# A change to a kernel

A Trainium2 kernel in raw Bass. Each change is traced through the code before it is run; then its result is given, and at the end why.

## The inputs

From the reference program:

~~~python
D_MODEL = 1024
BATCH = 1
SEQ = 256
DEPTH = 1
HEAD_DIM = 64
N_DIFF_HEADS = D_MODEL // 2 // (2 * HEAD_DIM)
DIFF_WIDTH = N_DIFF_HEADS * 2 * HEAD_DIM
N_DIL_HEADS = D_MODEL // 2 // HEAD_DIM
DIL_WIDTH = N_DIL_HEADS * HEAD_DIM
MIX_WIDTH = DIFF_WIDTH + DIL_WIDTH
DIL_PATTERNS = ((128, 1), (512, 4), (2048, 16))
N_BUCKETS = 32
REL_MAX_DIST = 1024
Q_BLOCK = 128
N_EXPERTS = 16
EC_K = 2
D_FF = 256 * ((8 * D_MODEL // 3 + 255) // 256)
NORM_EPS = 1e-6
SUBLN_EPS = 1e-5
NEG = -1e30
DEPTH_2 = 2
GRID_W = 64
CTX_LEN = 256
N_MIXERS = 3
ROPE_THETA = 10000.0
LN_EPS = 1e-5
RMS_EPS = 1e-6
D_FF_2 = 4 * D_MODEL
MLA_HEADS = 8
MLA_Q_RANK = 512
MLA_KV_RANK = 256
MLA_NOPE = 128
MLA_ROPE = 64
MLA_V = 128
NA_HEADS = 16
NA_HEAD_DIM = D_MODEL // NA_HEADS
NA_WIN_ROWS = 8
NA_WIN_COLS = 16
GQA_HEAD_DIM = 128
GQA_Q_HEADS = D_MODEL // GQA_HEAD_DIM
GQA_KV_HEADS = GQA_Q_HEADS // 4
GQA_GROUP = GQA_Q_HEADS // GQA_KV_HEADS
_drawn_inputs = setup_inputs
def setup_inputs(seed=0):
    out = dict(first_inputs(seed))
    for name, value in second_inputs(seed + 1).items():
        if name != "x":
            out[name + "_2"] = value
    return out
def setup_inputs(seed=0):
    import zlib
    import numpy as np
    out = dict(_drawn_inputs(seed))
    spreads = {}
    factors = {'lam_q1': 3.134,
     'lam_q2': 8.0,
     'subln_g': 4.225,
     'norm2_g': 3.586,
     'norm_f_g': 2.85,
     'mla_q_norm_2': 8.0,
     'mla_kv_norm_2': 8.0,
     'na_b_qkv_2': 8.0,
     'na_rpb_2': 8.0}
    for name, (base, spread) in spreads.items():
        noise = np.random.default_rng([zlib.crc32(name.encode()), seed]).standard_normal(out[name].shape)
        drawn = base * np.exp(spread * noise) if base else spread * noise
        out[name] = __import__('jax').numpy.asarray(drawn.astype(out[name].dtype))
    for name, factor in factors.items():
        out[name] = (out[name] * factor).astype(out[name].dtype)
    return out
~~~

## The kernel

This version passes the check below. Parts that the changes do not touch are left out, as marked.

~~~python
from contextlib import ExitStack
import numpy as np
import concourse.bass as bass
from concourse import mybir
F32 = mybir.dt.float32
ALU = mybir.AluOpType
ACT = mybir.ActivationFunctionType
AX = mybir.AxisListType
P = 128
D = 1024
KC = D // P
S = 256
NT = S // P
HD = 64
DIFF_HEADS, DIL_HEADS = 4, 8
HALF_W = D // 2
N_IN = 3 * D
N_EXPERTS = 16
CAP = 2 * S // N_EXPERTS
D_FF = 2816
FCH = D_FF // P
D_FF2 = 4096
MLA_HEADS, Q_RANK, KV_RANK, NOPE, ROPE = 8, 512, 256, 128, 64
# ... lines 24 to 62 left out
class Steps:
    def __init__(self, sem, names):
        self.sem, self.names, self.done = sem, list(names), 0
    def __call__(self, name):
        assert self.names[self.done] == name, (self.names[self.done], name)
        self.done += 1
        return 1
    def at(self, name):
        return self.names.index(name) + 1
class Count:
    def __init__(self, sem):
        self.sem, self.n = sem, 0
# ... lines 75 to 78 left out
    def __init__(self, mms, evac, on, last_of=()):
        self.mms, self.evac, self.on, self.last_of = mms, evac, on, last_of
def build(nc, A):
    ctx = ExitStack()
    with nc.Block(no_gpsimd_drain=True) as block, ctx:
        def sem(name):
            return ctx.enter_context(nc.semaphore(name))
        def sb(name, shape, on=None):
            return (on or ctx).enter_context(nc.sbuf_tensor(name, [P] + list(shape), F32))
        ps = ctx.enter_context(nc.psum_tensor("ps", [P, 8, 512], F32))
# ... lines 89 to 93 left out
        small = sb("small", [64])
        zeros = sb("zeros", [P])
# ... lines 96 to 104 left out
        job_done = Count(sem("job_done"))
# ... lines 106 to 125 left out
        released = {}
# ... lines 127 to 135 left out
        class Loop:
# ... lines 137 to 146 left out
            def arrived(self, pe, m, i):
                pe.wait_ge(slot_loaded[(self.n0 + i) % SLOTS], m * (16 * len(self.srcs) // SLOTS) + arrival[self.n0 + i])
                return self.n0 + i
# ... lines 150 to 177 left out
        def feed(sp, limit=None):
            while fed[0] < len(pieces) and (limit is None or fed[0] < limit):
                n = fed[0]
                if pieces[n] is None or (n >= SLOTS and n - SLOTS not in released):
                    return
                if n >= SLOTS:
                    sp.wait_ge(*released[n - SLOTS])
# ... lines 185 to 190 left out
        def arrived(pe, n):
            pe.wait_ge(slot_loaded[n % SLOTS], arrival[n])
        class Run:
            def __init__(self, jobs, banks=(0, 1, 2, 3)):
                self.jobs, self.banks = jobs, banks
                self.base = job_done.take(len(jobs))
                self.pos, self.count = [], {"act": 0, "dve": 0}
                self.first = {"act": job_act.take(sum(j.on == "act" for j in jobs)),
                              "dve": job_dve.take(sum(j.on == "dve" for j in jobs))}
                for j in jobs:
                    self.count[j.on] += 1
                    self.pos.append(self.count[j.on])
            def out_of(self, eng, i):
                j = self.jobs[i]
                s = job_act if j.on == "act" else job_dve
                eng.wait_ge(s.sem, self.first[j.on] + self.pos[i])
            def finished(self, eng):
# ... lines 208 to 213 stand in the diff
                    if i >= len(self.banks):
                        self.out_of(pe, i - len(self.banks))
                    bank = ps[:, self.banks[i % len(self.banks)], :]
                    for k, ((rows, lo, hi), lhsT, rhs, start, stop, tr, piece) in enumerate(j.mms):
                        if each is not None:
                            each(i, k)
                        if piece is not None and piece not in seen:
                            arrived(pe, piece)
                            seen.add(piece)
                        if tr:
                            last = nc.tensor.transpose(bank[0:rows, lo:hi], lhsT, rhs)
                        else:
                            last = nc.tensor.matmul(bank[0:rows, lo:hi], lhsT, rhs, start=start, stop=stop)
                    last.then_inc(job_done.sem, 1)
                    for piece in j.last_of:
                        released[piece] = (job_done.sem, self.base + i + 1)
            def ev(self, eng, on, lo=0, hi=None):
                for i, j in list(enumerate(self.jobs))[lo:hi]:
                    if j.on == on:
                        eng.wait_ge(job_done.sem, self.base + i + 1)
                        s = job_act if on == "act" else job_dve
                        j.evac(ps[:, self.banks[i % len(self.banks)], :]).then_inc(s.sem, 1)
        class Pass(Run):
            def __init__(self, jobs, banks, per, used=None):
                super().__init__(jobs, banks)
                self.per, self.used = per, used
            def part(self, i):
                w = 512 // self.per
                return ps[:, self.banks[i // self.per], w * (i % self.per):w * (i % self.per) + w]
            def pe(self, pe, free=None, beside=None, lo=0, hi=None):
                depth = len(self.jobs[0].mms)
                for k in range(depth)[lo:hi]:
                    if beside is not None:
                        beside(k)
                    for i, j in enumerate(self.jobs):
                        if k == 0 and free is not None:
                            free(pe, i)
                        _, lhsT, rhs, _, _, _, piece = j.mms[k]
                        if i == 0:
                            arrived(pe, piece)
                        last = nc.tensor.matmul(self.part(i), lhsT, rhs, start=(k == 0 and i % self.per == 0),
                                                stop=(k == depth - 1), skip_group_check=True)
                        if k == depth - 1:
                            last.then_inc(job_done.sem, 1)
                    if self.used is not None:
                        if k < depth - 1:
                            last.then_inc(self.used, 1)
                            released[piece] = (self.used, k + 1)
                        else:
                            released[piece] = (job_done.sem, self.base + len(self.jobs))
            def ev(self, eng, on):
                for i, j in enumerate(self.jobs):
                    if j.on == on:
                        eng.wait_ge(job_done.sem, self.base + (i // self.per + 1) * self.per)
                        j.evac(self.part(i)).then_inc((job_act if on == "act" else job_dve).sem, 1)
        class Turned(Pass):
# ... lines 270 to 276 left out
            def pe_scaled(self, pe, diag):
                for c in range(KC):
# ... lines 279 to 281 left out
                    last.then_inc(job_done.sem, 1)
# ... lines 283 to 288 left out
            def pe(self, pe, normed):
                for t in range(NT):
                    normed(pe, t)
                    for c in range(KC):
                        last = nc.tensor.transpose(self.part(c)[:, t * P:t * P + P], self.y[:, t, c * P:(c + 1) * P], ident)
                        if t == NT - 1:
                            last.then_inc(job_done.sem, 1)
            def pe_together(self, pe):
                for c in range(KC):
                    for t in range(NT):
                        last = nc.tensor.transpose(self.part(c)[:, t * P:t * P + P], self.y[:, t, c * P:(c + 1) * P], ident)
                    last.then_inc(job_done.sem, 1)
        class TurnedProducts:
# ... lines 302 to 312 left out
            def pe(self, pe, rows_free):
                H, T, run_t = self.H, self.T, self.run_t
                for g in range(len(self.ids)):
                    arrived(pe, self.ids[g])
                    if g == 1:
                        rows_free(pe)
                    if g >= 4:
                        pe.wait_ge(self.combined, g - 3)
                    W, sums = self.weights(g)
                    bank = 2 * (g % 4)
                    products = [(0, 0, W["11"], H["11"]), (0, 1, W["12"], H["21"]), (1, 2, W["22"], T[4]), (0, 3, sums[3], T[3]),
                                (1, 0, sums[1], T[1]), (0, 2, sums[2], T[2]), (1, 1, sums[4], H["22"])]
                    turned = {4: 1, 3: 2, 5: 3, 2: 4}
                    for n in (0, 1, 6, 4, 3, 5, 2) if g == 0 else range(7):
                        b, at, lhs, rhs = products[n]
                        if g == 0 and n < 2:
                            for c in range(4 * n, 4 * n + 4):
                                run_t.out_of(pe, c)
                        if g == 0 and n in turned:
                            pe.wait_ge(self.turned_sums, turned[n])
                        if n == 3:
                            pe.wait_ge(self.weight_sums, 2 * g + 1)
                        if n == 6:
                            pe.wait_ge(self.weight_sums, 2 * g + 2)
                        for k in range(4):
                            last = nc.tensor.matmul(ps[:, bank + b, at * P:at * P + P], lhs[:, k, :], rhs[:, k, :],
                                                    start=(k == 0), stop=(k == 3), skip_group_check=True)
                    last.then_inc(self.done, 1)
                    released[self.ids[g]] = (self.done, g + 1)
# ... lines 342 to 357 left out
            def turn_sums(self, dve):
                H, T, run_t = self.H, self.T, self.run_t
# ... lines 360 to 412 left out
        def transposes(n, src, dst, scale=None, bias=None):
            jobs = []
            for c in range(n):
                mms = [((P, t * P, t * P + P), src(t, c), ident, True, True, True, None) for t in range(NT)]
                ev, on = turn(c, dst(c), scale and scale(c), bias and bias(c), S)
                jobs.append(Job(mms, ev, on))
            return jobs
        def vc(i):
            return vcol[:, i:i + 1]
        class Attention:
# ... lines 423 to 430 left out
            def finished(self, eng):
                eng.wait_ge(out_done.sem, self.b["o"] + len(self.units))
            def pe(self, pe):
                for _ in self.pe_units(pe):
                    pass
            def pe_units(self, pe):
# ... lines 437 to 454 left out
                def times_values(u):
                    nt, nk = self.units[u]["nt"], 4 // self.units[u]["nt"]
                    pe.wait_ge(probT_sb.sem, self.b["ts"] + u + 1)
                    if u >= 1:
                        pe.wait_ge(out_done.sem, self.b["o"] + u)
                    for t in range(nt):
                        for c in range(nk):
                            col = (c * nt + t) * P
                            v = self.units[u]["v"](c)
                            o = 256 * (u % 2) + t * P
                            last = nc.tensor.matmul(ps[:, self.bank + 3, o:o + v.shape[1]], self.probsT[:, u % 2, col:col + P],
                                                    v, start=(c == 0), stop=(c == nk - 1))
                    last.then_inc(pv_done.sem, 1)
# ... lines 468 to 498 left out
            def dve_units(self, dve, own, tally):
# ... lines 500 to 507 left out
                def results(u):
# ... lines 509 to 511 left out
                    for t in range(unit["nt"]):
# ... lines 513 to 515 left out
                        if unit.get("minus") is not None:
# ... lines 517 to 522 left out
                for u, unit in enumerate(self.units):
# ... lines 524 to 538 left out
                    if unit.get("minus") is not None:
# ... lines 540 to 546 left out
        class PairAttention:
            PROBS, TURNS = 3, 3
            def __init__(self, name, units, pairs, probs, probsT, evac):
                self.units, self.pairs, self.probs, self.probsT, self.evac = units, pairs, probs, probsT, evac
                self.per = len(units) // len(pairs)
                self.scored, self.top, self.exped, self.inverse, self.scaled, self.turned, self.copied, self.valued, self.out = \
                    (sem(f"{name}_{n}") for n in ("scored", "top", "exp", "inverse", "scaled", "turned", "copied",
                                                  "valued", "out"))
            def finished(self, eng):
                eng.wait_ge(self.out, len(self.pairs))
# ... lines 557 to 563 stand in the diff
                        pe.wait_ge(self.top, 2 * (u - 1))
                    for b, lo, hi, lhsT, rhs, start, stop in self.units[u]["scores"]:
                        last = nc.tensor.matmul(ps[:, 2 * (u % 2) + b, lo:hi], lhsT, rhs, start=start, stop=stop,
                                                skip_group_check=True)
                    last.then_inc(self.scored, 1)
                def turn_over(u):
                    for b in range(2):
                        i = 2 * u + b
                        pe.wait_ge(self.scaled, i + 1)
                        if i >= self.TURNS:
                            pe.wait_ge(self.copied, i - self.TURNS + 1)
                        for c in range(4):
                            last = nc.tensor.transpose(ps[:, 4 + i % self.TURNS, c * P:c * P + P],
                                                       self.probs[:, u % self.PROBS, b, c * P:c * P + P], ident)
                        last.then_inc(self.turned, 1)
                def times_values(j):
                    pe.wait_ge(self.copied, 2 * self.per * (j + 1))
                    if j >= 1:
                        pe.wait_ge(self.out, j)
                    for out, lhsT, rhs, start, stop in self.pairs[j]["values"](ps[:, 7, 256 * (j % 2):256 * (j % 2) + S],
# ... lines 584 to 598 stand in the diff
                j, t = divmod(u, self.per)
                if j >= 2:
                    act.wait_ge(self.valued, j - 1)
                src = ps[:, 4 + i % self.TURNS, :].rearrange("p (c q) -> p c q", c=4)
                dst = self.probsT[j % 2][:, b, :, t * P:t * P + P]
                return nc.scalar.activation(dst, src, ACT.Identity)
            def act(self, act):
                for u in range(len(self.units) + 1):
# ... lines 607 to 614 left out
                    if u >= 1:
                        for b in range(2):
                            self.copy(act, u - 1, b).then_inc(self.copied, 1)
            def dve(self, dve):
# ... lines 619 to 635 left out
                self.result(dve, len(self.pairs) - 1)
# ... lines 637 to 639 left out
        class HeadPairs:
            PROBS, TURNS = 3, 2
            def __init__(self, name, units, values, out, probs, probsT):
                self.units, self.values, self.out_tile, self.probs, self.probsT = units, values, out, probs, probsT
                self.pairs = len(units) // NT
                self.scored, self.top, self.exped, self.inverse, self.scaled, self.turned, self.copied, self.valued, self.out = \
                    (sem(f"{name}_{n}") for n in ("scored", "top", "exp", "inverse", "scaled", "turned", "copied",
                                                  "valued", "out"))
            def finished(self, eng):
                eng.wait_ge(self.out, self.pairs)
# ... lines 650 to 655 stand in the diff
                    if u >= 2:
                        pe.wait_ge(self.exped, 2 * (u - 1))
                    for b, lo, hi, lhsT, rhs, start, stop in self.units[u]:
                        last = nc.tensor.matmul(ps[:, 2 * (u % 2) + b, lo:hi], lhsT, rhs, start=start, stop=stop,
                                                skip_group_check=True)
                    last.then_inc(self.scored, 1)
                def turn_over(u):
                    for b in range(2):
                        i = 2 * u + b
                        pe.wait_ge(self.scaled, i + 1)
                        if i >= self.TURNS:
                            pe.wait_ge(self.copied, i - self.TURNS + 1)
# ... lines 668 to 671 left out
                def times_values(j):
                    pe.wait_ge(self.copied, 2 * NT * (j + 1))
                    if j >= 2:
                        pe.wait_ge(self.out, j - 1)
                    for b in range(2):
                        for c in range(4):
                            last = nc.tensor.matmul(ps[:, 6 + j % 2, S * b:S * b + S], self.values(2 * j + b, c),
                                                    self.probsT[j % 2][:, b, c, :], start=(c == 0), stop=(c == 3),
                                                    skip_group_check=True)
                    last.then_inc(self.valued, 1)
                scores(0)
                scores(1)
                for u in range(n):
                    turn_over(u)
                    if u >= NT and u % NT == 0:
# ... lines 687 to 693 stand in the diff
                        for b in range(2):
                            act.wait_ge(self.top, 2 * u + b + 1)
                            if u >= self.PROBS:
# ... lines 697 to 702 left out
                    if u >= 1:
                        j, t = divmod(u - 1, NT)
                        for b in range(2):
# ... lines 706 to 709 left out
                            nc.scalar.activation(self.probsT[j % 2][:, b, :, t * P:t * P + P],
                                                 ps[:, 4 + i % self.TURNS, :].rearrange("p (c q) -> p c q", c=4),
                                                 ACT.Identity).then_inc(self.copied, 1)
            def dve(self, dve):
# ... lines 714 to 733 left out
                result(self.pairs - 1)
        class FirstAttention:
            def __init__(self, units, probs, probsT, fill):
                self.units, self.probs, self.probsT, self.fill = units, probs, probsT, fill
                self.scored, self.top, self.exped, self.inverse, self.scaled, self.turned, self.copied, self.valued, self.out = \
                    (sem(f"a1_{n}") for n in ("scored", "top", "exp", "inverse", "scaled", "turned", "copied", "valued", "out"))
# ... lines 740 to 744 left out
            def finished(self, eng):
                eng.wait_ge(self.out, len(self.units))
# ... lines 747 to 749 left out
            def pe(self, pe):
                def scores(u):
# ... lines 752 to 754 left out
                    for t in range(NT):
                        for b in range(2):
                            rows = slice(HD * b, HD * b + HD)
# ... lines 758 to 760 left out
                def turn_over(u):
                    for b, i in enumerate(self.turns[u]):
                        pe.wait_ge(self.scaled, 4 * u + (4 if len(self.turns[u]) == 1 else 2 * b + 2))
                        if i >= 2:
                            pe.wait_ge(self.copied, i - 1)
# ... lines 766 to 771 left out
                def times_values(u):
                    pe.wait_ge(self.copied, self.turns[u][-1] + 1)
                    if u >= 2:
                        pe.wait_ge(self.out, u - 1)
                    for out, lhsT, rhs, start, stop in self.units[u]["values"](ps[:, 4 + u % 2, 0:S], self.probsT[u % 2]):
                        last = nc.tensor.matmul(out, lhsT, rhs, start=start, stop=stop, skip_group_check=True)
                    last.then_inc(self.valued, 1)
# ... lines 779 to 789 left out
            def act(self, act, between):
                n = len(self.units)
                for u in range(n + 1):
# ... lines 793 to 801 left out
                    if u >= 1:
                        for b, i in enumerate(self.turns[u - 1]):
# ... lines 804 to 806 left out
                            nc.scalar.activation(self.probsT[(u - 1) % 2][:, b, :, :].rearrange("p c q -> p (c q)"),
                                                 ps[:, 2 + i % 2, :], ACT.Identity).then_inc(self.copied, 1)
# ... lines 809 to 893 left out
        def ln_names():
            return [f"ln_{n}{t}" for t in range(NT) for n in ("var", "done")]
# ... lines 896 to 920 left out
        def ln_act(act, acts, dves, which=""):
            act.wait_ge(dves.sem, dves.at("ln_var" + which))
            nc.scalar.activation(small[:, 42:44], small[:, 40:42], ACT.Sqrt).then_inc(acts.sem, acts("ln_sd" + which))
# ... lines 924 to 930 left out
        def ada_piece(pe, layer, i, base, bank0, first=0, last_k=KC - 1):
# ... lines 932 to 939 left out
            released[n] = (ada_done.sem, base + i + 1)
        def ada_jobs(layer, half, rows):
            jobs = []
            for b in range(2):
                chunk = 24 * half + 12 * b
                mms = [((P, P * c, P * c + P), rows[:, b, P * c:P * c + P], ident, True, True, True, None) for c in range(3)]
                def ev(bank, chunk=chunk):
                    src = bank[:, 0:ADA_W].rearrange("p (c j s) -> p j c s", c=3, j=4)[:, :, :, 0:2]
                    dst = modc[:, layer, chunk:chunk + 12, :].rearrange("p (j c) s -> p j c s", c=3)
                    add = vcol[:, V_ADA + 48 * layer + chunk:V_ADA + 48 * layer + chunk + 12]\
                        .rearrange("p (j c o) -> p j c o", c=3, o=1).to_broadcast([P, 4, 3, 2])
                    return nc.vector.tensor_tensor(dst, src, add, ALU.add)
# ... lines 952 to 959 left out
        def plan_square(w, rows=3):
            where = {}
# ... lines 962 to 990 left out
        early = ExitStack()
# ... lines 992 to 1003 left out
        a1 = Steps(sem("p1_act"), ["sq0", "sd", "h1", "silu", "lam"])
        v1 = Steps(sem("p1_dve"), ["zeros", "var", "inv", "h0", "cols", "lamsum", "scp"])
# ... lines 1006 to 1013 left out
        run_v = Run(cjobs[0:1])
# ... lines 1015 to 1017 left out
        def projections():
            jobs = []
            cols = [0, 512, 1536, 2048]
            for n in range(16):
                lo = cols[n // 4] + (n % 4) * P
                mms = [((P, 0, S), slot(id_in[k], N_IN)[:, lo:lo + P], hT[:, k, :], k == 0, k == KC - 1, False, id_in[k])
# ... lines 1024 to 1027 left out
        def value_jobs():
            jobs = []
            for n, lo in enumerate((1024, 2560)):
                for t in range(NT):
                    mms = [((P, 0, 512), hT[:, k, t * P:(t + 1) * P], slot(id_in[k], N_IN)[:, lo:lo + 512],
# ... lines 1033 to 1041 left out
        def _(pe):
# ... lines 1043 to 1053 left out
            def free(pe, i):
                run_p.out_of(pe, 2 * i)
                run_p.out_of(pe, 2 * i + 1)
            def beside(k):
# ... lines 1058 to 1080 left out
        def _(act):
# ... lines 1082 to 1084 left out
            rows = [("ada_b_2", V_ADA, 96), ("norm1_g", V_N1, 8), ("norm2_g", V_N2, 8), ("c_2", V_C, 8),
# ... lines 1086 to 1097 left out
            act.wait_ge(v1.sem, v1.at("zeros"))
# ... lines 1099 to 1102 left out
            nc.scalar.activation(small[:, 0:NT], small[:, 0:NT], ACT.Sqrt).then_inc(a1.sem, a1("sd"))
            act.wait_ge(v1.sem, v1.at("inv"))
            nc.scalar.activation(h[:, 1, :], x[:, 1, :], ACT.Identity, scale=small[:, 1:2]).then_inc(a1.sem, a1("h1"))
# ... lines 1106 to 1118 left out
        def _(dve):
            nc.vector.memset(zeros[:, :], 0.0).then_inc(v1.sem, v1("zeros"))
# ... lines 1121 to 1154 left out
        units = []
# ... lines 1156 to 1210 left out
        def moe_piece(e, i):
# ... lines 1212 to 1216 left out
            rows = down_d[bass.ds(e * D_FF, D_FF), :].rearrange("(p c) f -> p c f", p=P)
# ... lines 1218 to 1242 left out
        LEAD, PAIRS = 6, GROUPS // 4
# ... lines 1244 to 1273 left out
        pairs = Loop(pair_srcs, PAIRS)
# ... lines 1275 to 1278 left out
        ids_x = {}
# ... lines 1280 to 1290 left out
        id_nao = plan_square(A["na_w_o_2"].rearrange("l (k p) f -> p (l k) f", p=P), 2)
# ... lines 1292 to 1295 left out
        GATES = ((0, 2), (0, 5), (1, 2), (1, 5))
        def store_gate(eng, n):
            layer, which = GATES[n]
# ... lines 1299 to 1329 left out
        def out_jobs():
            jobs = []
            for t in range(NT):
                for half in range(2):
                    mms = [((P, 0, 512), hT[:, k, t * P:(t + 1) * P], sq_at(id_out, k, 512 * half, 512 * half + 512),
# ... lines 1335 to 1339 left out
        def turned_jobs():
            jobs = []
            for t in range(NT):
                for b in range(2):
                    mms = [((P, c * P, c * P + P), h[:, t, (4 * b + c) * P:(4 * b + c + 1) * P], ident, True, True, True, None)
                           for c in range(4)]
                    dst = hT[:, 4 * b:4 * b + 4, t * P:(t + 1) * P]
                    def ev(bank, b=b, dst=dst):
                        src = bank.rearrange("p (c s) -> p c s", c=4)
                        return nc.vector.tensor_copy(dst, src) if b else nc.scalar.activation(dst, src, ACT.Identity)
# ... lines 1350 to 1550 left out
        def modulated(layer, which, s, dst, off=0):
# ... lines 1552 to 1554 left out
        def gate_jobs(layer, which, s, gB, on=None):
            jobs = []
            for half in range(2):
                mms = [((P, c * P, c * P + P), mod(layer, which, 4 * half + c, s).to_broadcast([P, P]), ident,
# ... lines 1559 to 1570 left out
        def square_jobs(oT, where, s, gB):
            jobs = []
            for t in range(NT):
                for half in range(2):
                    mms = [((P, 0, 512), oT[:, k, t * P:(t + 1) * P], sq_at(where, k, 512 * half, 512 * half + 512),
                            k == 0, k == KC - 1, False, where[k][0]) for k in range(KC)]
                    part = streams[s][:, t, 512 * half:512 * half + 512]
                    gate = gB[:, 512 * half:512 * half + 512]
                    jobs.append(Job(mms, lambda bank, part=part, gate=gate: gated(bank, part, gate), "dve",
                                    sorted({n for n, _ in where.values()}) if (t, half) == (1, 1) else ()))
            return jobs
        class LatentAttention:
            def __init__(self, s, ids, buf, banks):
                self.s, self.buf = s, buf
                name = f"mla{s}"
                hT, qT, cq, ckv, kpe, cqT, ckvT, qpe, qpeT = (buf[k] for k in
# ... lines 1587 to 1591 left out
                for t in range(NT):
                    mms = [((P, 0, Q_RANK), hT[:, k, t * P:(t + 1) * P],
# ... lines 1594 to 1598 left out
                for t in range(NT):
                    mms = [((P, 0, w), hT[:, k, t * P:(t + 1) * P], slot(ids["dkv"][0], KC * w)[:, k * w:(k + 1) * w],
# ... lines 1601 to 1623 left out
                for t in range(NT):
                    mms = [((P, 0, 512), cqT[:, k, t * P:(t + 1) * P], uq(k, 0, 0), k == 0, k == 3, False,
# ... lines 1626 to 1628 left out
                for hh in range(MLA_HEADS):
                    mms = [((P, 0, S), uq(k, hh * (NOPE + ROPE), NOPE), cqT[:, k, :], k == 0, k == 3, False,
# ... lines 1631 to 1640 left out
                for hh in range(MLA_HEADS):
                    mms = [((P, 0, S), slot(ids["ukv"][k], 2 * D)[:, 256 * hh:256 * hh + P], ckvT[:, k, :], k == 0, k == 1,
# ... lines 1643 to 1645 left out
                for t in range(NT):
                    for half in range(2):
                        def wv(k, half=half):
                            return slot(ids["ukv"][k], 2 * D).rearrange("p (h f) -> p h f", f=256)[:, 4 * half:4 * half + 4, P:256]
                        mms = [((P, 0, 512), ckvT[:, k, t * P:(t + 1) * P], wv(k), k == 0, k == 1, False, ids["ukv"][k])
# ... lines 1651 to 1655 left out
                self.a = Steps(sem(f"{name}_act"), rms_names(4) if s else ["sq0", "sq1", "sd_q", "sq2", "sq3", "sd_kv"])
                self.v = Steps(sem(f"{name}_dve"), ["var", "norms"] if s else ["var_q", "norm_q", "var_kv", "norms", "rope_q"])
                if s == 0:
                    units = []
                    for j in range(MLA_HEADS // 2):
                        for t in range(NT):
# ... lines 1662 to 1666 left out
                            for n, rot in enumerate((kpeTc, kpeT)):
                                for b in range(2):
                                    rows = slice(HD * b, HD * b + HD)
# ... lines 1670 to 1745 left out
            def tokens_act(self, act):
# ... lines 1747 to 1753 left out
                def root(i, after, name):
                    act.wait_ge(v.sem, v.at(after))
                    nc.scalar.activation(small[:, i:i + 2], small[:, i:i + 2], ACT.Sqrt).then_inc(a.sem, a(name))
# ... lines 1757 to 1832 left out
        buf = {"hT": hT, "qT": sb("c_qT", [KC, S], ex), "qpe": sb("c_qpe", [NT, 512], ex), "qpeT": sb("c_qpeT", [4, S], ex)}
# ... lines 1834 to 1843 left out
        gB = view(buf["qpe"], 1, D)[:, 0, :]
        m_relu, m_h1 = view(buf["qT"], 4, 512)[:, 0:2, :], view(buf["qT"], 4, 512)[:, 2:4, :]
        CB = (4, 5, 6, 7)
        run_ada1 = Run(ada_jobs(1, 0, rows0[:, 0:2, :]), (6, 7))
        lat = LatentAttention(1, ids_c, buf, CB)
# ... lines 1849 to 1859 left out
        def ctx_w(name, k, lo, n):
            piece = slot(ids_c[name + str(k // 2)], 2 * D)
            return piece[:, (k % 2) * D + lo:(k % 2) * D + lo + n]
        jobs = []
        for n in range(KC):
            mms = [((P, 0, S), ctx_w("nk", k, n * P, P), buf["hT"][:, k, :], k == 0, k == KC - 1, False, ids_c[f"nk{k // 2}"])
# ... lines 1866 to 1869 left out
        jobs = []
        for t in range(NT):
            for half in range(2):
                mms = [((P, 0, 512), buf["hT"][:, k, t * P:(t + 1) * P], ctx_w("nv", k, 512 * half, 512), k == 0, k == KC - 1,
                        False, ids_c[f"nv{k // 2}"]) for k in range(KC)]
                def ev(bank, t=t, half=half):
                    part = slice(512 * half, 512 * half + 512)
                    return nc.vector.tensor_tensor(cx[:, t, part], bank, vbc[:, part], ALU.add)
                jobs.append(Job(mms, ev, "dve"))
        run_nv = Pass(jobs, CB, 1, nv_used)
        ca = Steps(sem("ctx_act"), ["ln_sd", "ln_sd2"])
        cv = Steps(sem("ctx_dve"), ["ln_var", "ln_done", "ln_var2", "ln_done2"])
# ... lines 1882 to 1953 left out
        def expert_act(act, e, beside=None):
# ... lines 1955 to 1958 left out
            nc.scalar.activation(hgT[:, 0:512], ps[:, 3, :], ACT.Identity, scale=0.5).then_inc(e_trA, 1)
# ... lines 1960 to 1962 left out
            nc.scalar.activation(ye[:, 0:512], ps[:, UP, :], ACT.Identity).then_inc(e_yA, 1)
        def expert_dve(dve, e, beside=None):
# ... lines 1965 to 1985 left out
        def _(pe):
# ... lines 1987 to 2049 left out
            def straight(e):
                def piece(i):
# ... lines 2052 to 2062 left out
            with pe.Fori(0, PAIRS) as m:
                for d in range(2):
                    def piece(i):
# ... lines 2066 to 2119 left out
        def _(act):
            nc.scalar.activation(small[:, 63:64], zeros[:, 0:1], ACT.Identity).then_inc(e_sc, 1)
# ... lines 2122 to 2158 left out
            act.dma_start(kc_dram, buf["qT"][:, :, :].rearrange("p k s -> p (k s)")).then_inc(kc_stored, 16)
            expert_act(act, FINAL)
        @block.vector
        def _(dve):
# ... lines 2163 to 2206 left out
            for t in range(NT):
                for half in range(2):
                    last = gated(ps[:, CB[2 * t + half], :], cx[:, t, 512 * half:512 * half + 512],
                                 gB[:, 512 * half:512 * half + 512])
# ... lines 2211 to 2222 left out
        gB = sb("gB", [D], second)
# ... lines 2224 to 2227 left out
        af, vf = Steps(sem("pf_act"), ["sq0", "sd"]), Steps(sem("pf_dve"), ["var", "diag"])
# ... lines 2229 to 2231 left out
        def _(act):
            nc.scalar.activation(small[:, 60:61], zeros[:, 0:1], ACT.Sqrt)
            act.wait_ge(e_add, 2 * N_EXPERTS + 1)
            nc.scalar.activation(gB[:, :], x[:, 0, :], ACT.Square, accum_out=inv_f[:, 0:1]).then_inc(af.sem, af("sq0"))
# ... lines 2236 to 2239 left out
            nc.scalar.activation(inv_f, inv_f, ACT.Sqrt).then_inc(af.sem, af("sd"))
# ... lines 2241 to 2244 left out
        def _(dve):
# ... lines 2246 to 2251 left out
            nc.vector.tensor_scalar(inv_f, inv_f, 1.0 / D, 1e-6, ALU.mult, ALU.add).then_inc(vf.sem, vf("var"))
            dve.wait_ge(af.sem, af.at("sd"))
            link(dve, nc.vector.reciprocal(inv_f, inv_f))
# ... lines 2255 to 2276 stand in the diff
            def _(sp):
                feed(sp)
            @block.scalar
            def _(act):
                att.finished(act)
# ... lines 2282 to 2290 stand in the diff
                    beside.act(act)
# ... lines 2292 to 2302 stand in the diff
                    for half in range(2):
                        i = 2 * t + half
                        run_w.ev(dve, "dve", i, i + 1)
                        run_w.out_of(dve, i)
# ... lines 2307 to 2309 left out
            def banks_free(eng):
                run_w.finished(eng)
            def normed(eng, t):
                eng.wait_ge(v.sem, v.at(f"ln_done{t}"))
            return banks_free, normed
        def mlp(name, layer, s, ids, banks_free, input_normed, prefetch=None, beside=None, tail=None, finish=None, mixed=None):
# ... lines 2316 to 2323 left out
            run_t = Turned(x, lambda c: hT[:, c, :], lambda c: fold[:, 0, c:c + 1], lambda c: fold[:, 1, c:c + 1],
                           (2, 3, 4, 5) if beside else (0, 1, 2, 3))
            a, v = Steps(sem(f"{name}_act"), ["ln_sd0", "ln_sd1"]), Steps(sem(f"{name}_dve"), ["gain"] + ln_names())
# ... lines 2327 to 2334 left out
            H = {"11": hT[:, upper, here], "12": hT[:, upper, there], "21": hT[:, lower, here], "22": hT[:, lower, there]}
            T = {i + 1: tokens[:, i, :, :] for i in range(4)}
# ... lines 2337 to 2372 left out
            def _(pe):
                if beside:
# ... lines 2375 to 2377 left out
                    pe.wait_ge(beside.rows_out, 1)
                else:
                    run_t.pe(pe, input_normed)
                def first(g):
# ... lines 2382 to 2413 left out
                    released[ids[1, g]] = (first_done.sem, fb + g + 1)
# ... lines 2415 to 2431 left out
                for g in range(FAST):
# ... lines 2433 to 2435 left out
                    if g < FAST - 1:
# ... lines 2437 to 2443 left out
                        released[ids[2, g]] = (mlp_used.sem, used + g + 1)
                    else:
# ... lines 2446 to 2448 left out
                        released[ids[2, g]] = (products_done.sem, pb + 7)
# ... lines 2450 to 2462 left out
                for g in range(FAST, GROUPS):
                    released[ids[2, g]] = (mlp_used.sem, used + FAST - 1 + 3)
# ... lines 2465 to 2595 left out
            def normed(eng, t):
                eng.wait_ge(v.sem, v.at(f"ln_done{t}"))
            return normed
        st = ExitStack()
        buf = {k: sb(f"x_{k}", shape, st) for k, shape in
               {"hT": [KC, S], "qT": [MLA_HEADS, S], "work": [3 * D], "ckv": [NT, KV_RANK + ROPE], "kpe": [NT, 2 * ROPE],
                "ckvT": [2, S], "qpeT": [4, S], "kT": [KC, S], "kpeT": [S], "va": [NT, D]}.items()}
        for i, (k, n) in enumerate((("cq", NT), ("cqT", 4), ("qpe", NT))):
            buf[k] = buf["work"][:, D * i:D * (i + 1)].rearrange("p (a b) -> p a b", a=n)
        lat = LatentAttention(0, ids_x, buf, (0, 1, 2, 3))
# ... lines 2606 to 2608 left out
        def _(pe):
            pe.wait_ge(vf.sem, vf.at("diag"))
            lat.tokens_pe(pe)
            lat.run_q.finished(pe)
            lat.att.pe(pe)
# ... lines 2614 to 2620 left out
        def _(act):
            lat.tokens_act(act)
            load_gate(act, 0, gB)
            lat.att.act(act)
        @block.vector
        def _(dve):
            lat.tokens_dve(dve)
            lat.att.dve(dve)
        class SecondHalf:
            def __init__(self):
                self.rows = ada_rows
# ... lines 2632 to 2638 left out
            def dve_rest(self, dve):
                dve.wait_ge(ada_done.sem, ada1_base + 2 * KC)
                dve.wait_ge(self.rows_out, 1)
                for b in range(2):
                    row = self.rows[:, b, :]
                    last = nc.vector.tensor_tensor(row, ps[:, 2 + b, 0:ADA_W], row, ALU.add)
                last.then_inc(self.rows_out, 1)
            def act(self, act):
                act.wait_ge(ada_done.sem, ada1_base + SPLIT)
# ... lines 2648 to 2655 stand in the diff
        window_loaded = sem("na_window_loaded")
        def load_window(act):
            act.wait_ge(rpb_stored, 16)
            for half in range(2):
# ... lines 2660 to 2665 left out
        class BiasTables:
            def __init__(self):
                self.cleared, self.ready = sem("na_zeros"), sem("na_tables")
            def pool(self, pool):
                banks_free(pool)
# ... lines 2671 to 2683 left out
        normed = mlp("mlp_x", 0, 0, mlp_x, banks_free, normed, load_window, second_half, tables, mixed=lat.att)
# ... lines 2685 to 2692 left out
        qT = kTc
        vb = gB
# ... lines 2695 to 2697 left out
        na_gain = sem("na_gain")
# ... lines 2699 to 2714 left out
        jobs = []
        for t in range(NT, 2 * NT):
            for half in range(2):
                mms = [((P, 0, 512), hT2[:, k, t * P:(t + 1) * P],
                        slot(id_nv[k // 2], 2 * D)[:, (k % 2) * D + 512 * half:(k % 2) * D + 512 * half + 512],
                        k == 0, k == KC - 1, False, id_nv[k // 2]) for k in range(KC)]
                def ev(bank, t=t, half=half):
                    return nc.vector.tensor_tensor(va(t)[:, 512 * half:512 * half + 512], bank,
                                                   vb[:, 512 * half:512 * half + 512], ALU.add)
                jobs.append(Job(mms, ev, "dve", id_nv if (t, half) == (3, 1) else ()))
        run_v = Run(jobs, (0, 1, 2, 3))
        run_a = Run(ada_jobs(1, 1, ada_rows), (4, 5))
        @block.tensor
        def _(pe):
# ... lines 2729 to 2731 left out
            run_qk.pe(pe, lambda pe: pe.wait_ge(second_half.rows_out, 2))
            pe.wait_ge(run_qk.combined, 6)
            run_v.pe(pe)
            pe.wait_ge(run_qk.combined, 7)
            run_a.pe(pe)
# ... lines 2737 to 2748 left out
        def _(dve):
            link(dve, nc.vector.tensor_scalar(bq[:, :], vcol[:, V_BQKV:V_BQKV + KC], HD ** -0.5, None, ALU.mult))
            run_qk.dve(dve, second_half.dve_rest)
# ... lines 2752 to 2754 left out
            last.then_inc(na_gain, 1)
            dve.wait_ge(na_loaded, 16)
            run_v.ev(dve, "dve")
            run_a.ev(dve, "dve")
            run_a.finished(dve)
# ... lines 2760 to 2763 left out
        oT = qT
        units, pairs_na = [], []
        for j in range(KC):
            for t in range(NT):
# ... lines 2768 to 2771 left out
                units.append({"scores": [(b, 0, 512, qT[HD * b:HD * b + HD, j, t * P:(t + 1) * P],
                                          kT[HD * b:HD * b + HD, j, :], True, True) for b in range(2)], "table": table})
            def values(bank, turned, j=j):
                return [(bank[32 * q:32 * q + 32, :], va(c)[:, P * j + 32 * q:P * j + 32 * q + 32], turned[:, q // 2, c, :],
                         c == 0, c == 3) for c in range(4) for q in range(4)]
            pairs_na.append({"values": values})
# ... lines 2778 to 2788 stand in the diff
            run_a.finished(sp)
            store_gate(sp, 2)
            store_gate(sp, 3)
            load_gate(sp, 2, gB)
            feed(sp)
        @block.scalar
        def _(act):
            att.act(act)
        @block.vector
        def _(dve):
# ... lines 2799 to 2805 stand in the diff
        out_ready = sem("out_ready")
        OUT_PARTS = [[(0, D)], [(0, 512), (512, D)]]
        def finish(dve, a, v, t):
            inv = small[:, 42 + t:43 + t]
# ... lines 2810 to 2821 left out
        normed = mlp("mlp_n", 1, 0, mlp_n, banks_free, normed, finish=finish, mixed=att)
# ... lines 2823 to 2850 left out
~~~

## The check

Each version is built for the chip and then run in the instruction-level simulator with its race detector on. The run must end, and the outputs must be finite and agree with the reference within bounds. A version can fail by a data race, a semaphore race, a deadlock, NaN or inf, wrong values, a read of memory that it has not written, or a refusal by the build. The simulator fills memory that was never written with NaN and refuses most reads of bytes that still belong to an earlier tile. The race detector takes semaphore waits and drains, with what follows from them, as order. Queue order serves between TensorE's matmuls and transposes, except in the row-tile case below; on another engine it does not order a compute instruction's write after an earlier compute instruction's read, whatever the distance. It also counts as data races, when nothing orders them, two engines on one PSUM bank and 32-partition quadrant, reads included; two matmuls from different row tiles of one tiling mode into one bank and quadrant; and two Pool instructions in which different Q7 cores both read or both write the same 16 partitions, the cores being counted from each operand's start partition. A wait on an engine's compute instruction covers its earlier compute instructions. Most reads of SBUF or PSUM bytes last written under another tensor's name are refused, padding included.

## Change 1, to the kernel above

~~~diff
--- before.py
+++ after.py
@@ -208,6 +208,16 @@
                 for on, s in (("act", job_act), ("dve", job_dve)):
                     if self.count[on]:
                         eng.wait_ge(s.sem, self.first[on] + self.count[on])
+            def pe_depth(self, pe, i, lo, hi):
+                j = self.jobs[i]
+                bank = ps[:, self.banks[i], :]
+                for (rows, a, b), lhsT, rhs, start, stop, _, piece in j.mms[lo:hi]:
+                    arrived(pe, piece)
+                    last = nc.tensor.matmul(bank[0:rows, a:b], lhsT, rhs, start=start, stop=stop)
+                if hi == len(j.mms):
+                    last.then_inc(job_done.sem, 1)
+                    for piece in j.last_of:
+                        released[piece] = (job_done.sem, self.base + i + 1)
             def pe(self, pe, lo=0, hi=None, each=None):
                 seen = set()
                 for i, j in list(enumerate(self.jobs))[lo:hi]:
@@ -557,7 +567,9 @@
             def column(self, kind, u, b):
                 at = 8 * kind + 2 * (u % 4) + b
                 return small[:, at:at + 1]
-            def pe(self, pe):
+            def all_but_last(self, eng):
+                eng.wait_ge(self.out, len(self.pairs) - 1)
+            def pe(self, pe, free):
                 last_u = len(self.units) - 1
                 def scores(u):
                     if u >= 2:
@@ -584,15 +596,18 @@
                                                                                self.probsT[j % 2]):
                         last = nc.tensor.matmul(out, lhsT, rhs, start=start, stop=stop, skip_group_check=True)
                     last.then_inc(self.valued, 1)
+                self.last_values = lambda: times_values(len(self.pairs) - 1)
+                free(pe, 0)
                 scores(0)
+                free(pe, 1)
                 scores(1)
+                free(pe, 2)
                 for u in range(len(self.units)):
                     turn_over(u)
                     if u >= self.per and u % self.per == 0:
                         times_values(u // self.per - 1)
                     if u + 2 <= last_u:
                         scores(u + 2)
-                times_values(len(self.pairs) - 1)
             def copy(self, act, u, b):
                 i = 2 * u + b
                 act.wait_ge(self.turned, i + 1)
@@ -650,6 +665,8 @@
             def column(self, kind, u, b):
                 at = 8 * kind + 2 * (u % 4) + b
                 return small[:, at:at + 1]
+            def all_but_last(self, eng):
+                eng.wait_ge(self.out, self.pairs - 1)
             def pe(self, pe):
                 n = len(self.units)
                 def scores(u):
@@ -687,7 +704,7 @@
                         times_values(u // NT - 1)
                     if u + 2 < n:
                         scores(u + 2)
-                times_values(self.pairs - 1)
+                self.last_values = lambda: times_values(self.pairs - 1)
             def act(self, act):
                 for u in range(len(self.units) + 1):
                     if u < len(self.units):
@@ -2255,22 +2272,21 @@
             for t in range(NT):
                 last = nc.vector.tensor_scalar(diag[:, t, :], ident, inv_f[:, t:t + 1], None, ALU.mult)
             last.then_inc(vf.sem, vf("diag"))
-        def mixer_end(name, layer, s, att, o, oT, where, before=None, beside=None, lnb_free=None):
-            pre, act_pre, dve_post = before or ([], None, None)
-            run_pre = Run(pre)
-            run_t = Run(transposes(KC, lambda t, c: o[:, t, c * P:(c + 1) * P], lambda c: oT[:, c, :]) if o is not None else [])
-            run_w = Run(square_jobs(oT, where, s, gB), (4, 5, 6, 7))
-            a, v = Steps(sem(f"{name}_act"), ["pre", "ln_sd0", "ln_sd1"]), Steps(sem(f"{name}_dve"), ln_names())
+        def mixer_end(name, layer, s, att, oT, where, early, beside=None, lnb_free=None):
+            run_w = Run(square_jobs(oT, where, s, gB), (6, 4, 5, 7))
+            a, v = Steps(sem(f"{name}_act"), ["ln_sd0", "ln_sd1"]), Steps(sem(f"{name}_dve"), ln_names())
             gate_at = gate_loaded.n
             @block.tensor
             def _(pe):
+                att.all_but_last(pe)
+                run_w.pe_depth(pe, 0, 0, early)
+                att.last_values()
+                run_w.pe_depth(pe, 1, 0, early)
                 att.finished(pe)
-                pe.wait_ge(a.sem, a.at("pre"))
-                run_pre.pe(pe)
-                run_pre.finished(pe)
-                run_t.pe(pe)
-                run_t.finished(pe)
-                run_w.pe(pe)
+                for i in range(2):
+                    run_w.pe_depth(pe, i, early, KC)
+                for i in range(2, 4):
+                    run_w.pe_depth(pe, i, 0, KC)
                 if beside:
                     beside.pe_sum(pe)
             @block.sync
@@ -2282,9 +2298,7 @@
                 if lnb_free:
                     lnb_free(act)
                 load_ln(act, 1, layer, lnb)
-                last = act_pre(act) if act_pre else nc.scalar.activation(small[:, 60:61], zeros[:, 0:1], ACT.Identity)
-                last.then_inc(a.sem, a("pre"))
-                run_t.ev(act, "act")
+                nc.scalar.activation(small[:, 60:61], zeros[:, 0:1], ACT.Sqrt)
                 for t in range(NT):
                     ln_root(act, a, v, t)
                 if beside:
@@ -2292,11 +2306,6 @@
             @block.vector
             def _(dve):
                 att.finished(dve)
-                run_pre.ev(dve, "dve")
-                run_pre.finished(dve)
-                if dve_post:
-                    dve_post(dve)
-                run_t.ev(dve, "dve")
                 fold_ln(dve, fold, 0, layer, layer, 3)
                 dve.wait_ge(gate_loaded.sem, gate_at)
                 for t in range(NT):
@@ -2648,8 +2657,7 @@
                 row_out(self.rows[:, 0, :], 0, "act")
                 row_out(self.rows[:, 1, :], 1, "act").then_inc(self.rows_out, 1)
         second_half = SecondHalf()
-        banks_free, normed = mixer_end("mla0_end", 0, 0, lat.att, None, buf["qT"], ids_x["o"],
-                                       None, second_half)
+        banks_free, normed = mixer_end("mla0_end", 0, 0, lat.att, buf["qT"], ids_x["o"], KC - 2, second_half)
         st.close()
         window_st = ExitStack()
         naw = sb("na_window", [NA_HEADS, NA_WIN], window_st)
@@ -2778,11 +2786,17 @@
         att = PairAttention("na", units, pairs_na, probs, probsT, lambda j, bank: nc.vector.tensor_copy(oT[:, j, :], bank))
         @block.tensor
         def _(pe):
-            run_v.finished(pe)
-            run_a.finished(pe)
             pe.wait_ge(run_qk.stored, KC)
             pe.wait_ge(kc_loaded, 16)
-            att.pe(pe)
+            def free(pe, stage):
+                if stage == 0:
+                    run_v.out_of(pe, 0)
+                    run_v.out_of(pe, 1)
+                elif stage == 1:
+                    run_v.finished(pe)
+                else:
+                    run_a.finished(pe)
+            att.pe(pe, free)
         @block.sync
         def _(sp):
             run_v.finished(sp)
@@ -2799,7 +2813,7 @@
             dve.wait_ge(tables.cleared, 1)
             dve.wait_ge(tables.ready, 1)
             att.dve(dve)
-        banks_free, normed = mixer_end("na_end", 1, 0, att, None, oT, id_nao, lnb_free=lambda act: act.wait_ge(na_gain, 1))
+        banks_free, normed = mixer_end("na_end", 1, 0, att, oT, id_nao, KC - 1, lnb_free=lambda act: act.wait_ge(na_gain, 1))
         st.close()
         window_st.close()
         stored = sem("stored")
~~~

### Trace

1. The hunks in order.
- `Run.pe_depth(pe, i, lo, hi)`: issues matmuls `lo..hi` of job `i` in `self.banks[i]`; increments `job_done` only when `hi == len(j.mms)`.
- `PairAttention`: adds `all_but_last` (waits `out >= pairs - 1`), and `pe` takes `free`, called at stages 0, 1 and 2. The last `times_values` becomes `self.last_values`.
- `HeadPairs`: the same `all_but_last` and `last_values`.
- `mixer_end`: loses `run_pre`, `run_t` and Step "pre". `run_w` banks go from (4, 5, 6, 7) to (6, 4, 5, 7), and its first two jobs start before the last values product.
- ACT: the "pre" activation becomes a Sqrt on `small[:, 60:61]`.
- DVE: the `run_pre` and `run_t` evacuations and `dve_post` go.
- Callers: `early` is `KC - 2` for mla0 and `KC - 1` for na. The na tensor block replaces two `finished` waits with `free`.

2. `pe_depth` counts. With `KC = 8`, job 0 runs (0, 6) then (6, 8) in mla0, and (0, 7) then (7, 8) in na. Start is `k == 0` and stop is `k == KC - 1`, so each bank sees one start and one stop. `job_done` rises once per job, in the order 0, 1, 2, 3, which matches `self.base + i + 1` in `ev`. The four jobs have four distinct banks, so no `out_of` wait is needed among them. `released` is set by job 3, (t, half) = (1, 1), at its `hi == 8` call.

3. Are the early `oT` columns written? In mla0, `all_but_last` waits `out >= 3`. Pairs 0..2 hold heads 0..5, and `values(2 * j + b, c)` gives two heads per pair, so k = 0..5 is covered. In na, `out >= 7` covers `oT[:, j, :]` for j = 0..6 and `early = 7` reads k = 0..6. The remaining k follow `att.finished(pe)`. Both limits match.

4. Banks in mla0 (`HeadPairs`, `TURNS = 2`). There are 8 units and 4 pairs. Scores use banks 0 to 3, turns use 4 and 5 (`4 + i % self.TURNS`), and values use `6 + j % 2`. Job 0 takes bank 6, whose last use is the j = 2 product. Its DVE reader is counted in `out >= 3`, so bank 6 is free. `last_values` is j = 3, bank 7, and waits `copied >= 2 * 2 * 4 = 16`, which is every turn. Job 1 in bank 4 comes after that wait, and jobs 2 and 3 (banks 5, 7) come after `finished`. This caller holds.

5. Banks in na (`PairAttention`, `TURNS = 3`). Units are `KC * NT = 16`, pairs 8, per = 2. Turns are i = 0..31 in bank `4 + i % self.TURNS`, so banks 4, 5 and 6. Values use bank 7. Job 0 is again in bank 6, so the question is which turn used bank 6 last and whether its copy has been waited for.
- i = 29: 29 % 3 = 2, bank 6 (unit 14, b = 1).
- i = 30: bank 4. i = 31: bank 5.
The last user of bank 6 is turn 29. Its reader is the ACT copy of `ps[:, 4 + i % self.TURNS, :]`, the 30th increment of `copied`.

6. What PE knows when it issues job 0.
- `turn_over(15)`: for i = 30, `copied >= 28`; for i = 31, `copied >= 31 - 3 + 1 = 29`. That covers copies 0..28, one short of 29.
- `times_values(6)`, issued at u = 14, waited `copied >= 2 * 2 * 7 = 28`.
- `scaled >= 32` is waited before turn 31. The ACT loop takes the exponents of unit u (left out) and then `self.copy(act, u - 1, b)`. If unit 15's exponents stand before the copies of unit 14, as the loop's shape suggests, this says nothing of copy 29.
- `all_but_last`: `out >= 7`, meaning the result of pair 6 was evacuated. That needs `valued >= 7`, which needs only `copied >= 28`.
The wait that would cover copy 29 is `copied >= 32`, inside `self.last_values()`, and it comes after `run_w.pe_depth(pe, 0, 0, early)`.

7. Could another path order it? The DVE loop of `PairAttention` is largely left out. Its printed role, evacuating values, gives no reason to wait on `copied`. The weight arrivals inside `pe_depth` wait on DMA loads, whose issuer waits on `released` marks set by earlier tensor work such as `run_qk`; none printed names `copied`. In `mixer_end`, sync only calls `feed(sp)`. No printed chain reaches increment 30.

8. Consequence. Job 0's first matmul has `start=True` and writes `bank[0:P, 0:512]`, all of bank 6 in all four quadrants, while ACT may still be reading the same bytes for copy 29. The Trainium skill's PSUM page says two engines on one bank and quadrant must be guarded by a semaphore, and that the hardware does not arbitrate. The race detector counts the unordered pair whatever the simulated timing, and the bytes themselves overlap. The old code waited `att.finished(pe)`, `out >= 8`, which followed `copied >= 32`; that wait was lost for job 0.

9. The other na hunk. Scores of unit 0 use banks 0 and 1: `run_v.out_of` for jobs 0 and 1 covers both. Unit 1 uses banks 2 and 3 after `run_v.finished`. Turns begin after `run_a.finished`, whose banks are 4 and 5. Bank 6 and bank 7 were last used by `run_qk`, and `stored >= KC` stays in front. Values of `va` are read after `run_v.finished`. No gap is found here.

10. Removed waits in `mixer_end`. Both callers already passed `None` for `o` and for `before`, so `run_pre` and `run_t` were empty. Step "pre" ordered only a dummy activation on `small[:, 60:61]`. The Sqrt there reads `zeros`, which was set long before. The new Steps list drops the name, so its assertion still meets "ln_sd0" first.

11. Deadlock check. `finished` comes after `last_values` on PE. ACT's copies and DVE's last result need only turns already issued and `valued`, so `out` reaches 8. The tensor queue does not wait on itself.

12. Weighing. The mla0 call is sound because `TURNS` is 2 there and bank 6 belongs to values. In na, bank 6 is a turn bank whose final copy (count 30) is beyond the 29 that PE has waited for. The missing order holds on every schedule, so the forecast is a PSUM data race between the early projection of `na_end` and the ACT copy of turn 29. The remaining doubt is a wait hidden in the left-out DVE or ACT lines.

Verdict before the run: it fails with a data race (chance of passing: 8 in 100).

### Result

The version failed with a data race.

~~~text
PsumBankConflict: PSUM bank conflict (core 0): PE WRITE(ps) and the earlier Activation READ(ps) both use PSUM bank 6, partitions 0-31, and nothing orders them: the earlier instruction is Activation instruction #438 and engine PE is only synchronized with Activation instructions through #437.
Prior Instruction I-9963 : ACT Activation wait:S[na_valued]>=6 out=[dt.float32@na_hT_set+3072:[[4096, 128], [256, 4], [1, 128]]] in=[dt.float32@ps_set+3072:[[4096, 128], [1, 512]], 0, 1, 0] func=ActivationFunctionType.Identity  update:S[na_copied]++1
Current Instruction I-10196 :  PE Matmult wait:S[slot7_loaded]>=1056 out=[dt.float32@ps_set+3072:[[4096, 128], [1, 512]]] in=[dt.float32@ring_set+21504:[[24576, 128], [1, 512]], dt.float32@kTc_set:[[2048, 128], [1, 128]]] start_tensor_calc=True stop_tensor_calc=False tile_size=(128, 128) tile_position=(0, 0) 
~~~

## Trying a fix

Steps 5, 6 and 8 found this: PE's `start=True` write (I-10196) hits bank 6, while Activation #438 (I-9963), known only through #437, is copy 29. A `copied >= 30` wait is needed before job 0; `PairAttention.all_but_last` serves it without touching mla0.

~~~diff
--- before.py
+++ after.py
@@ -570,4 +570,5 @@
             def all_but_last(self, eng):
                 eng.wait_ge(self.out, len(self.pairs) - 1)
+                eng.wait_ge(self.copied, 2 * len(self.units) - 2)
             def pe(self, pe, free):
                 last_u = len(self.units) - 1
~~~

With 16 units the added count is 30, exactly the increment of copy 29, the last reader of bank 6. Its turn is already issued and it needs only `valued >= 6`, so PE cannot block itself. Increments 31 and 32 follow the counted ones on ACT, so the wait brings no semaphore race. Banks 4, 5 and 7 keep their later waits. What remains is a fault behind this one, perhaps in the reordered `free` waits or left-out lines; a pass is likely. Chance of passing: 89 in 100.

The patched version passed the check.

The run confirms that PE lacked the order behind copy 29; it does not test the `free` stages or the mla0 call alone, and the patched version was not run on a chip. The patch cures the fault: 30 is the exact count, so no surplus order is added. It gives up only job 0's overlap with that copy. The same wait could stand in front of `run_w.pe_depth(pe, 0, 0, early)`, for na alone.

## Why change 1 failed

The deciding rule is in the check and in the Trainium skill's PSUM page: two engines on one bank and quadrant need a semaphore, and the hardware does not arbitrate. Before the change, `att.finished(pe)` preceded every `run_w` matmul. A chip is exposed too: on overlap the page gives error 1004 and wrong read data, and the start matmul could overwrite the transposed probabilities before the copy (not run).

The trace in hindsight. Steps 5 and 6 decided it, and their counts hold.

Step 1 is false in "its first two jobs start before the last values product": only job 0 does, since `att.last_values()` stands before `run_w.pe_depth(pe, 1, 0, early)`, as step 4 says.

Step 10 is false in "ordered only a dummy activation": by the check's rule, a wait on an ACT instruction covers that engine's earlier ones, so the removed "pre" wait also covered the ACT copies, as `att.finished` already did.

Step 6's order of exponents before copies and step 7's absence of another path rested on left-out lines; the message settles that nothing ordered the pair. Step 9's statement on `run_qk` partly rested on left-out lines. The patched version keeps the mla0 call of step 4 and the free stages of step 9, so the check accepts both. No second fault was named.

To carry over. When early matmuls are moved ahead of an attention's final wait into one of its turn banks, compute the last turn index in that bank from `TURNS` and compare its copy's count with the largest count PE has already waited for, directly or through another engine's waits, separately for each class that shares the helper.
